# A change to a kernel

A Trainium2 kernel in raw Bass. Each change is traced through the code before it is run; then its result is given, and at the end why.

## The inputs

From the reference program:

~~~python
D_MODEL = 1024
BATCH = 1
SEQ = 512
DEPTH = 1
DEC_BATCH = 8
DEC_SEQ = 4
PAST_LEN = 4096
PAGE_SIZE = 128
HEAD_DIM = 64
MIX_WIDTH = D_MODEL
ML_WIDTH = D_MODEL // 4
ML_HEADS = ML_WIDTH // HEAD_DIM
ML_CHUNK = 64
LRU_WIDTH = D_MODEL // 4
LRU_BLOCKS = LRU_WIDTH // HEAD_DIM
LRU_C = 8.0
CONV_W = 4
NSA_WIDTH = MIX_WIDTH - ML_WIDTH - LRU_WIDTH
NSA_HEADS = NSA_WIDTH // HEAD_DIM
NSA_KV_HEADS = 2
NSA_REP = NSA_HEADS // NSA_KV_HEADS
NSA_KV_WIDTH = NSA_KV_HEADS * HEAD_DIM
CMP_BLK = 32
CMP_HID = 2 * HEAD_DIM
SLC_BLK = 64
N_SEL = 16
WINDOW = 512
WIN_QBLK = 128
SEL_QBLK = 128
FORCE_BONUS = 100.0
XA_HEADS = 4
XA_HEAD_DIM = 128
XA_INNER = XA_HEADS * XA_HEAD_DIM
N_MEM = 256
N_GROUPS = 4
EXP_PER_GROUP = 4
N_EXPERTS = N_GROUPS * EXP_PER_GROUP
EXP_FF = 256
TOP_FINE = 2
EPS = 1e-6
NEG = -1e30
IN_NAMES = ('ml_q', 'ml_k', 'ml_v', 'ml_o', 'ml_i', 'ml_f', 'lru_x', 'lru_g', 'nsa_q', 'k_cmp', 'v_cmp', 'k_slc', 'v_slc', 'k_win', 'v_win', 'nsa_gate')
~~~

The reference program's inputs, by name, type and shape:

~~~text
x_prompt: float32 [1, 512, 1024]
x_sample: float32 [8, 4, 1024]
cache_nsa_kv: float32 [1, 320, 128, 4, 2, 64]
state_nsa_win: float32 [1, 8, 512, 2, 2, 64]
state_mlstm_C: float32 [1, 8, 4, 64, 64]
state_mlstm_n: float32 [1, 8, 4, 64]
state_mlstm_m: float32 [1, 8, 4]
state_rglru_h: float32 [1, 8, 256]
state_rglru_conv: float32 [1, 8, 3, 256]
cache_mem_kv: float32 [1, 8, 256, 2, 4, 128]
page_table: int32 [8, 32]
mem_prompt: float32 [1, 256, 1024]
norm_mix: float32 [1, 1024]
w_in: float32 [1, 1024, 2848]
ml_i_bias: float32 [1, 4]
ml_f_bias: float32 [1, 4]
conv_w: float32 [1, 4, 256]
conv_b: float32 [1, 256]
lru_wa: float32 [1, 4, 64, 64]
lru_ba: float32 [1, 256]
lru_wx: float32 [1, 4, 64, 64]
lru_bx: float32 [1, 256]
lru_lambda: float32 [1, 256]
phi_w1: float32 [1, 2, 2048, 128]
phi_b1: float32 [1, 2, 128]
phi_w2: float32 [1, 2, 128, 64]
cmp_pos: float32 [1, 2, 32, 64]
mix_norm: float32 [1, 1024]
w_out: float32 [1, 1024, 1024]
norm_xa: float32 [1, 1024]
norm_mem: float32 [1, 1024]
xa_wq: float32 [1, 1024, 512]
xa_wkv: float32 [1, 1024, 1024]
xa_wo: float32 [1, 512, 1024]
norm_ffn: float32 [1, 1024]
router_gw: float32 [1, 1024, 4]
router_gb: float32 [1, 4]
router_ew: float32 [1, 1024, 16]
router_eb: float32 [1, 16]
exp_w_gate: float32 [1, 16, 1024, 256]
exp_w_up: float32 [1, 16, 1024, 256]
exp_w_down: float32 [1, 16, 256, 1024]
final_norm: float32 [1024]
~~~

## The kernel

This version passes the check below. Parts that the changes do not touch are left out, as marked.

~~~python
from contextlib import ExitStack
import numpy as np
import concourse.bass as bass
from concourse import mybir
F32 = mybir.dt.float32
I32 = mybir.dt.int32
F32R = mybir.dt.float32r
ALU = mybir.AluOpType
ACT = mybir.ActivationFunctionType
AX = mybir.AxisListType.X
P = 128
D = 1024
# ... lines 13 to 15 left out
TS = NB * ST
# ... lines 17 to 21 left out
PAGE, PAST = 128, 4096
NPB = PAST // PAGE
CT = PAST // 256
# ... lines 25 to 28 left out
NE, FF = 16, 256
NOV = (2 * NT) // (P + 1)
# ... lines 31 to 53 left out
def shape_constants():
# ... lines 55 to 108 left out
    past = (slope[:, None] * (np.arange(PAST)[None, :] - qpos[:, None])).astype(np.float32)
    past = past.reshape(32, 2, 2, 4, P, 2).transpose(3, 0, 1, 2, 5, 4).reshape(P, PAST // 4)
# ... lines 111 to 114 left out
    return c, prompt, past, heads
class Chain:
    def __init__(self, eng, sem, base=0):
        self.eng, self.sem, self.base, self.n = eng, sem, base, 0
    def step(self, ins):
        self.n += 1
        ins.then_inc(self.sem, 1)
        self.eng.wait_ge(self.sem, self.base + self.n)
# ... lines 123 to 134 left out
def build(nc, I, O, K):
    with ExitStack() as ctx:
        sem = Semaphores(nc)
# ... lines 138 to 177 left out
        def split_and_take(eng, n_turns, split_, take):
# ... lines 179 to 181 left out
            if n_turns > 1:
                with eng.Fori(1, n_turns) as it:
# ... lines 184 to 212 left out
        def output_here(eng, name, it, u):
            eng.wait_ge(w_done[u % 2], it * 2 + stage[name][0] // 2 + u // 2 + 1)
# ... lines 215 to 290 left out
        def store(eng, dst, src, scattered=False):
            stores[0] += 16
            return eng.dma_start(dst, src, allow_slow_non_contiguous=scattered).then_inc(out_dma, 16)
# ... lines 294 to 307 left out
        with ExitStack() as c1:
# ... lines 309 to 316 left out
            turned, turned_out = sem("turned"), sem("turned_out")
            tiles = [(P, xT, P * q) for q in range(QT)] + [(TS, xT, TP)] + [(P, mT, 0), (P, mT, P)]
            block = nc.Block()
            with block:
                @block.sync
                def _(sp):
                    sp.dma_start(cst[:, 0:P], K["const"][:, 0:P]).then_inc(const_here, 16)
# ... lines 324 to 326 left out
                    for n, src in enumerate(xs):
                        if n >= 2:
                            sp.wait_ge(turned, 2 * n - 2)
                        sp.dma_start(xtok[0:tiles[n][0], n % 2, :], src).then_inc(x_here[n % 2], 16)
                        if n == 1:
                            sp.dma_start(cst[:, P:NCST], K["const"][:, P:NCST]).then_inc(rest_here, 16)
# ... lines 333 to 373 left out
                def _(pe):
                    pe.wait_ge(const_here, 16)
                    n = 0
                    for j, (rows, _, _) in enumerate(tiles):
                        pe.wait_ge(x_here[j % 2], 16 * (j // 2 + 1))
                        for half in range(2):
# ... lines 380 to 385 left out
                            mm.then_inc(turned, 1)
# ... lines 387 to 389 left out
                    pe.transpose(work[n % 2][:, 0:V_END], vecs, ident[0:V_END, 0:V_END]).then_inc(turned, 1)
# ... lines 391 to 410 left out
                def _(dve):
                    n = 0
                    for rows, dst, at in tiles:
                        for half in range(2):
                            dve.wait_ge(turned, n + 1)
# ... lines 416 to 419 left out
                    dve.wait_ge(turned, n + 1)
# ... lines 421 to 462 left out
        with nc.Block() as block:
# ... lines 464 to 508 left out
            def copy_out(eng, par):
                for n, (srcs, rows, dst) in enumerate(groups):
                    if n % 2 == par:
                        eng.wait_ge(tok_turned, n + 1)
                        src = work[n % 4][0:rows, 0:P * len(srcs)].rearrange("p (k c) -> p k c", c=P)
                        ins = eng.activation(dst, src, ACT.Copy) if par == 0 else eng.tensor_copy(dst, src)
# ... lines 515 to 691 left out
        def load_phi1(sp, dst, kv, sem_):
            sp.dma_start(dst[:, :, :], I["phi_w1"][0, kv].rearrange("(c p) h -> p c h", p=P)).then_inc(sem_, 16)
        with ExitStack() as c4:
# ... lines 695 to 740 left out
            with nc.Block() as block:
                @block.sync
                def _(sp):
# ... lines 744 to 762 left out
                    load_phi1(sp, phi1k, 0, phi1_here)
# ... lines 764 to 1025 left out
                        if kt == 1:
                            dve.tensor_tensor(Cn[:, h, :, :], Cn[:, h, :, :],
                                              db[:, h, :].unsqueeze(2).to_broadcast([HD + 1, NB, HD]), ALU.mult)\
                                .then_inc(cn_scaled, 1)
                        if kt == 2:
                            dve.tensor_scalar(vws[:, h, 0:HD], toks[:, TV + k, o:o + HD], cols[0:TS, QT, 1, h:h + 1],
                                              None, ALU.mult)
                        if n == len(steps) - 1:
                            dve.tensor_copy(vw[:, :, :, HD], cols[:, 0:QT, 1, :])
                            dve.tensor_copy(vws[:, :, HD], cols[0:TS, QT, 1, :]).then_inc(vw_ready, 1)
                        if kt == QT - 1 and h % 2:
                            finish(h // 2)
                    def spread_keys(h):
                        k, o = h // 2, HD * (h % 2)
                        dve.tensor_tensor(KM[:, h % 2, :, :],
                                          toks[:, TK + k, o:o + HD].unsqueeze(1).to_broadcast([TS, NB, HD]),
                                          const("inb", TS).unsqueeze(2).to_broadcast([TS, NB, HD]), ALU.mult)\
                            .then_inc(km_ready, 1)
                    spread_keys(0)
                    spread_keys(1)
                    dve.wait_ge(cn_scaled, MLH)
                    for h in range(MLH):
                        dve.wait_ge(cn_mm, h + 1)
                        if h + 2 < MLH:
                            spread_keys(h + 2)
                        dve.scalar_tensor_tensor(out=Cn[:, h, :, :],
                                                 in0=work[1 + h % 2][0:HD + 1, :].rearrange("p (b d) -> p b d", b=NB),
                                                 scalar=HD ** -0.5, in1=Cn[:, h, :, :], op0=ALU.mult, op1=ALU.add)\
                            .then_inc(cn_out, 1)
                    dve.wait_ge(cp_mm, 1)
                    dve.tensor_scalar(Cp[:, :, :], work[3][0:HD + 1, 0:256].rearrange("p (h d) -> p h d", h=MLH),
                                      HD ** -0.5, None, ALU.mult).then_inc(cp_out, 1)
        sem.end_part()
        def turn_cmp(pe, raw, dst):
            for j in range(4):
                mm = pe.transpose(dst[:, P * j:P * j + P], raw[:, j, :, :].rearrange("p a d -> p (a d)"), ident)
            return mm
        def hidden(pe, w1, ZT, nblk, dst):
            for kv in range(2):
                for c in range(16):
                    mm = pe.matmul(dst[:, 2 * nblk * kv:2 * nblk * (kv + 1)], w1[kv][:, c, :],
                                   ZT[:, kv, c, :, :].rearrange("p g n -> p (g n)"), start=(c == 0), stop=(c == 15))
            return mm
        def load_phi(sp, w1, w2, sem_):
# ... lines 1070 to 1075 stand in the diff
        kcp = mixed.enter_context(nc.sbuf_tensor("kcp", [P, PCB], F32))
        vexp = mixed.enter_context(nc.sbuf_tensor("vexp", [P, REP, G, HD], F32))
        tab = mixed.enter_context(nc.sbuf_tensor("tab", [P, 8, TP], F32))
        tab_here, pg_here = sem("tab_here"), sem("pages_here")
        pages = stdt[0:1, 0:NB * NPB].bitcast(I32)
        with ExitStack() as c5:
            def t5(name, shape):
                return c5.enter_context(nc.sbuf_tensor(name, shape, F32))
            w1 = (phi1k, t5("w1p", [P, 16, P]))
            w2 = t5("w2p", [P, 3, P])
            NCOL = G * PCB + 1
            ZT = t5("ZTp", [P, 2, 16, NCOL])
            hid = t5("hid", [P, 2, G, PCB])
            hrep = t5("hrep", [P, G, REP, PCB])
            vrep = t5("vrep", [P, HD])
            qb_zero, scaled = sem("QB_zero"), sem("q_scaled")
            phi_here, w2_zero = sem("phi_here"), sem("w2_zero")
            z_mm, z_out, hb_ready, h_mm, h_ready, hrep_ready, kv_mm, vrep_ready = (
                sem(f"pcmp_{n}") for n in ("z_mm", "z_out", "hb", "h_mm", "h", "hrep", "kv_mm", "vrep"))
            with nc.Block() as block:
                @block.sync
                def _(sp):
                    sp.wait_ge(w2_zero, 1)
                    load_phi(sp, (None, w1[1]), w2, phi_here)
                    sp.dma_start(tab[:, :, :], K["prompt"]).then_inc(tab_here, 16)
                    sp.dma_start(pages[:, :], I["page_table"].rearrange("b n -> (b n)").rearrange("(a n) -> a n", a=1))\
                        .then_inc(pg_here, 16)
                @block.gpsimd
                def _(pool):
                    pool.memset(QB[:, :, :], 0.0).then_inc(qb_zero, 1)
                    pool.memset(w2[:, :, :], 0.0).then_inc(w2_zero, 1)
                @block.tensor
                def _(pe):
                    for j in range(2):
                        turn_cmp(pe, raw[:, j, :, :, :], work[j]).then_inc(z_mm, 1)
                    pe.transpose(work[2][:, 0:32], pos[:, :], ident[0:32, 0:32]).then_inc(z_mm, 1)
                    pe.wait_ge(phi_here, 64)
                    pe.wait_ge(z_out, 3)
                    for kv in range(2):
                        for c in range(16):
                            mm = pe.matmul(work[3][:, NCOL * kv:NCOL * kv + NCOL], w1[kv][:, c, :], ZT[:, kv, c, :],
                                           start=(c == 0), stop=(c == 15))
                    mm.then_inc(h_mm, 1)
                    pe.wait_ge(h_ready, 1)
                    for g in range(G):
                        mm = pe.matmul(work[1][:, 0:PCB], w2[:, g, :], hid[:, 0, g, :], start=(g == 0), stop=(g == 1))
                    mm.then_inc(kv_mm, 1)
                    pe.wait_ge(hrep_ready, 1)
                    for g in range(G):
                        mm = pe.matmul(work[2][HD * g:HD * g + HD, 0:HD], hrep[:, g, :, :].rearrange("p r n -> p (r n)"),
                                       w2[:, 2, 0:HD], start=True, stop=True)
# ... lines 1127 to 1320 left out
                        if n >= 4:
                            dve.wait_ge(pt_mm, n - 3)
                        c.step(dve.tensor_tensor_reduce(Pb[:, n % 4, 0:L], work[n % 4][:, 0:L],
                                                        tab[:, REP * g + r, TP - L:TP], 1.0, -3e38, ALU.add, ALU.max,
                                                        stat[:, n % 4, 0:1]))
                        dve.tensor_scalar(stat[:, n % 4, 1:2], stat[:, n % 4, 0:1], -1.0, None, ALU.mult)\
                            .then_inc(s_max, 1)
                    top(0)
                    top(1)
                    for n, (r, br, qt, g) in enumerate(steps6):
                        dve.wait_ge(p_exp, n + 1)
                        c.step(dve.reciprocal(stat[:, n % 4, 3:4], stat[:, n % 4, 2:3]))
                        h = 8 * (br + 1) + REP * g + r
                        dve.tensor_scalar(Pb[:, n % 4, 0:P * qt + P], Pb[:, n % 4, 0:P * qt + P], stat[:, n % 4, 3:4],
                                          gate_p[:, qt, h:h + 1], ALU.mult, ALU.mult).then_inc(d_ready, 1)
                        if n + 2 < len(steps6):
                            top(n + 2)
        mixed.close()
        with ExitStack() as c7:
            def t7(name, shape, dt=F32):
                return c7.enter_context(nc.sbuf_tensor(name, shape, dt))
            R = 32
            w1 = [t7(f"w1s{kv}", [P, 16, P]) for kv in range(2)]
            w2 = t7("w2s", [P, 3, P])
            past, masked = t7("past", [P, PAST // 4]), t7("masked", [P, PAST // 4])
            ss = t7("ss", [P, 2, 512])
            sw = t7("sw", [P, P])
            sn = t7("sn", [R, 2, TS])
            rawc = t7("rawc", [P, CT // 2, 2, 2, P])
            kv = t7("kv", [P, CT, 2, 2, P])
            rw = t7("rw", [P, 4, 2, P])
            ZT = t7("ZTs", [P, 2, 16, G, NCB])
            hid = t7("hids", [P, 2, G, NCB])
            kc = t7("kcs", [P, NCB])
            vc = t7("vcs", [NCB, P])
            KTb = t7("KTb", [P, 4, 512])
            PTs, PT0 = t7("PTs", [P, 2, 512]), t7("PT0", [P, 7 * R])
            pn = t7("pn", [R, NCB])
            sel = t7("sel", [R, 4, 65])
            top8 = t7("top8", [R, 2, 8])
            bnb = stdt[0:R, NB * NPB:NB * NPB + 2]
            st = t7("st", [R, 8])
            gm = t7("gm", [P, 12])
            blk = t7("blk", [P, 4, 4])
# ... lines 1365 to 1371 stand in the diff
            rw_here = sem("rw_here")
            z_mm, h_mm, h_ready, kc_mm, kc_out = (sem(f"s_{n}") for n in ("z_mm", "h_mm", "h", "kc_mm", "kc_out"))
            z_out = [sem(f"s_z_out{n}") for n in ("a", "v")]
            cs_mm, pn_exp, pn_sub, pn_ready, imp_mm, imp_out = (
                sem(f"s_{n}") for n in ("cs_mm", "pn_exp", "pn_sub", "pn", "imp_mm", "imp_out"))
            kt_mm, kt_out, sl_mm, sl_out = (
                sem(f"s_{n}") for n in ("kt_mm", "kt_out", "sl_mm", "sl_out"))
            m_ready, e_ready, pt_mm, pt_out, pt2_out, o_mm, o_ready, ot_mm, chain7 = (
                sem(f"s_{n}") for n in ("m", "e", "pt_mm", "pt_out", "pt2_out", "o_mm", "o", "ot_mm", "chain"))
            part_sub, part_exp = sem("s_part_sub"), sem("s_part_exp")
            NKT = CT // 2 + 1
            NO = 5
            def settled(dve, i=0):
                dve.memset(bnb[:, i:i + 1], 0.0)
            def settled_pe(pe, n=0, sem_=None, bank_=gemm_big[0]):
                ins = pe.transpose(bank_[:, 0:P], ident, ident)
                if n:
                    ins.then_inc(sem_, n)
            cache = I["cache_nsa_kv"][0].rearrange("n (p a) c g d -> n p a c (g d)", a=2)
            def page_numbers(eng_type, b, j):
                _, page = nc.values_load_multi_w_load_instructions(
                    pages[0:1, bass.ds(b * NPB + 2 * j, 16)], engines=[eng_type],
                    min_val=0,
                    max_val=I["cache_nsa_kv"].shape[1] - 1)
                return page
            def page_half(eng, dst, page, half, kinds):
                return eng.dma_start(dst[64 * half:64 * half + 64, :, :, :].rearrange("p a c n -> p a (c n)"),
                                    cache[bass.ds(page, 1), :, :, kinds, :].rearrange(
# ... lines 1400 to 1407 stand in the diff
                    if turned is not None:
                        eng.wait_ge(z_mm, turned + (j + 1))
                        eng.wait_ge(pg_here, 16)
                    for half in range(2):
                        page_half(eng, raw_slot(j), page[2 * (j % 8) + half], half, slice(0, 2)).then_inc(here(j), 16)
            early, late = range(CT // 2), range(CT // 2, CT)
            SP, POOL = mybir.EngineType.SP, mybir.EngineType.Pool
            COPIER = [0, 1, 0, 0, 1, 0, 0, 1, 0, 1, 0, 0, 1, 0, 1, 0]
            def o_at(br, rows=slice(0, P)):
                return work[3][rows, P * br:P * br + P]
            def group(j):
# ... lines 1419 to 1425 stand in the diff
                who = COPIER[j]
                eng.wait_ge(z_out[who], b * COPIER.count(who) + (COPIER[:j].count(who) + 1))
            def copy_z(copy, eng, b, tiles, who):
                for j in tiles:
                    if COPIER[j] != who:
                        continue
                    eng.wait_ge(z_mm, b * CT + (j + 1))
                    for g in range(G):
                        for a in range(2):
                            ins = copy(ZT[HD * a:HD * a + HD, :, :, g, 8 * j:8 * j + 8],
                                       z_bank(j)[HD * g:HD * g + HD, 256 * a:256 * a + 256].rearrange(
                                           "p (v n c) -> p v c n", v=2, c=16))
                    ins.then_inc(z_out[who], 1)
# ... lines 1439 to 1447 stand in the diff
                        sp.wait_ge(o_mm, b * NO + 1)
                        sp.dma_start(rw[:, :, :, :], I["state_nsa_win"][0, bass.ds(b, 1)].rearrange(
                            "b (c p) v g d -> p (b c) v (g d)", p=P)).then_inc(rw_here, 16)
                        for j in range(CT):
                            sp.wait_ge(o_mm, b * NO + (2 + j // 4))
# ... lines 1453 to 1458 stand in the diff
                def _(pool):
                    pool.memset(w2[:, :, :], 0.0).then_inc(s_w2z, 1)
                    pool.wait_ge(pg_here, 16)
                    load_raw(pool, POOL, lambda j: rawc_here[j], 0, early, None)
# ... lines 1463 to 1473 stand in the diff
                                pe.wait_ge(rawc_here[j], b * 32 + 32)
                            elif b == 0:
                                pe.wait_ge(raw0_here[j - CT // 2], 32)
                            else:
                                pe.wait_ge(rawc_here[j], b * 32)
                            if j >= 2:
                                copied(pe, b, j - 2)
# ... lines 1481 to 1495 stand in the diff
                        if b:
                            pe.wait_ge(pt2_out, b)
                        for g in range(G):
                            pe.matmul(gemm_big[0][:, 0:NCB], w2[:, g, :], hid[:, 0, g, :], start=(g == 0), stop=(g == 1))
                        for g in range(G):
                            mm = pe.matmul(gemm_big[0][:, P + HD * g:P + HD * g + HD], hid[:, 1, g, :], w2[:, 2, 0:HD],
                                           start=True, stop=True)
                        mm.then_inc(kc_mm, 1)
                    def compressed_scores(b):
                        pe.wait_ge(kc_out, b + 1)
                        if b:
                            pe.wait_ge(sl_out, b * 3)
                        pe.matmul(gemm_big[1][0:R, 0:NCB], QB[:, b, :], kc[:, :], start=True, stop=True)
                        for i, new in enumerate((ksn, kwn)):
                            mm = pe.matmul(gemm_big[1][0:R, P * (2 + i):P * (2 + i) + TS], QB[:, b, :], new[:, :],
                                           start=True, stop=True)
                        mm.then_inc(cs_mm, 1)
                    def importance(b):
                        pe.wait_ge(pn_ready, b + 1)
                        pe.matmul(gemm_big[1][0:R, P:2 * P], const("grp", R), pn[:, :], start=True, stop=True)\
                            .then_inc(imp_mm, 1)
                    def keys(b, n):
                        if n:
                            pe.wait_ge(kv_here[n - 1], b * 64 + 64)
                        else:
                            pe.wait_ge(rw_here, b * 16 + 16)
                        if n >= 2:
                            pe.wait_ge(kt_out, b * NKT + n - 1)
                        elif b:
                            pe.wait_ge(kt_out, b * NKT)
                        if n < 2 and b + 1 < NB:
                            copied(pe, b + 1, AHEAD - 2 + n)
                        for i in range(4):
                            src = kv[:, 2 * n - 2 + i // 2, i % 2, 0, :] if n else rw[:, i, 0, :]
                            mm = pe.transpose(gemm_small[n % 2][:, P * i:P * i + P], src, ident)
                        mm.then_inc(kt_mm, 1)
                    def window_scores(b):
                        pe.wait_ge(kt_out, b * NKT + 1)
                        pe.wait_ge(imp_out, b + 1)
                        for i in range(4):
                            mm = pe.matmul(gemm_big[1][group(i), 0:P], QB[:, b, :], KTb[:, 3, P * i:P * i + P],
                                           start=True, stop=True)
                        mm.then_inc(sl_mm, 1)
                    def scores(b, h):
                        pe.wait_ge(kt_out, b * NKT + 5 + 4 * h)
                        if h:
                            pe.wait_ge(sl_out, b * 3 + 1)
                        for j in range(4):
                            mm = pe.matmul(gemm_big[h][group(j), :], QB[:, b, :], KTb[:, j, :], start=True, stop=True)
                        mm.then_inc(sl_mm, 1)
                    def turn_new(b):
                        pe.wait_ge(e_ready, b * 2 + 2)
                        pe.transpose(work[0][:, 0:P], sw[:, :], ident)
                        pe.transpose(work[0][:, P:P + R], pn[:, :], ident[0:R, 0:R])
                        for i in range(2):
                            mm = pe.transpose(work[0][0:TS, P + R * (i + 1):P + R * (i + 2)], sn[:, i, :],
                                              ident[0:R, 0:R])
                        mm.then_inc(pt_mm, 1)
                    def turn(b, h):
                        bank_ = (work[1], gemm_big[0])[h]
                        for i in range(4):
                            mm = pe.transpose(bank_[:, P * i:P * i + P], ss[:, h, P * i:P * i + P], ident)
                        mm.then_inc(pt_mm, 1)
                    def values_new(b):
                        pe.wait_ge(pt_out, b * 2 + 1)
                        for i in range(4):
                            pe.matmul(o_at(1, group(i)), PT0[:, R * i:R * i + R], rw[:, i, 1, :],
                                      start=True, stop=(i > 0))
                        pe.matmul(o_at(1, group(0)), PT0[0:TS, P + 2 * R:P + 3 * R], vnew[:, 1, :],
                                  start=False, stop=True)
                        pe.matmul(o_at(2, group(0)), PT0[:, P:P + R], vc[:, :], start=True, stop=True)
                        pe.matmul(o_at(0, group(0)), PT0[0:TS, P + R:P + 2 * R], vnew[:, 0, :],
                                  start=True, stop=False).then_inc(o_mm, 1)
                    def values(b, h, u):
                        if h == 0:
                            pe.wait_ge(pt_out, b * 2 + 2)
                        else:
                            pe.wait_ge(pt2_out, b + 1)
                        for a in range(2):
                            for j in range(4):
                                at = P * (2 * u + a) + R * j
                                mm = pe.matmul(o_at(0, group(j)), PTs[:, h, at:at + R], kv[:, 8 * h + 4 * u + j, a, 1, :],
                                               start=(h + u + a == 0 and j > 0), stop=(h + u + a == 3))
                        mm.then_inc(o_mm, 1)
                    def turn_out(b):
                        pe.wait_ge(o_ready, b + 1)
                        pe.matmul(work[3][:, 3 * P:3 * P + R], Os[:, :], const("fold"), start=True, stop=True)\
# ... lines 1583 to 1590 stand in the diff
                    compressed_scores(0)
                    keys(0, 1)
                    importance(0)
                    for b in range(NB):
                        more = b + 1 < NB
                        ahead = range(AHEAD) if b + 2 < NB else ()
                        window_scores(b)
                        for n in range(2, NKT):
                            keys(b, n)
                            if more:
                                turn_raw(b + 1, with_step(n))
                            if n == 3 and b:
# ... lines 1603 to 1616 stand in the diff
                            compressed_keys(b + 1)
                        values(b, 0, 1)
                        turn_raw(b + 2, ahead[0:1])
                        if more:
                            compressed_scores(b + 1)
                        values(b, 1, 0)
                        turn_raw(b + 2, ahead[1:2])
                        values(b, 1, 1)
                        if more:
                            importance(b + 1)
                        turn_raw(b + 2, ahead[2:4])
                        if more:
                            keys(b + 1, 0)
                            keys(b + 1, 1)
                    turn_out(NB - 1)
                @block.scalar
                def _(act):
                    def copy(dst, src):
                        return act.activation(dst, src, ACT.Copy)
                    def compressed(b):
                        act.wait_ge(h_mm, b + 1)
                        for kv_ in range(2):
                            ins = act.activation(hid[:, kv_, :, :].rearrange("p g n -> p (g n)"),
                                                 work[2][:, 256 * kv_:256 * kv_ + 256], ACT.Gelu_apprx_tanh,
                                                 bias=hb[:, kv_:kv_ + 1])
                        ins.then_inc(h_ready, 1)
                        act.wait_ge(kc_mm, b + 1)
                        act.activation(kc[:, :], gemm_big[0][:, 0:NCB], ACT.Copy)
                        if b:
                            act.wait_ge(o_mm, b * NO + 1)
                        act.activation(vc[:, :], gemm_big[0][:, P:2 * P], ACT.Copy).then_inc(kc_out, 1)
                        act.wait_ge(pn_sub, b + 1)
                        act.activation(pn[:, :], pn[:, :], ACT.Exp, bias=st[:, 1:2], accum_out=st[:, 2:3])\
                            .then_inc(pn_exp, 1)
                    def keys_out(b, n):
                        act.wait_ge(kt_mm, b * NKT + n + 1)
                        if n >= 5:
                            act.wait_ge(sl_mm, b * 3 + 2)
                        elif n >= 2:
                            act.wait_ge(sl_mm, b * 3 + 1)
                        elif b:
                            act.wait_ge(sl_mm, b * 3)
                        if n:
                            j, u = 2 * ((n - 1) % 2), (n - 1) // 2 % 2
                            act.activation(KTb[:, j:j + 2, 256 * u:256 * u + 256],
                                           gemm_small[n % 2][:, :].rearrange("q (j k) -> q j k", j=2),
                                           ACT.Copy).then_inc(kt_out, 1)
                        else:
                            act.activation(KTb[:, 3, :], gemm_small[0][:, :], ACT.Copy).then_inc(kt_out, 1)
                    copy_z(copy, act, 0, range(CT), 0)
                    copy_z(copy, act, 1, range(AHEAD), 0)
                    compressed(0)
                    keys_out(0, 0)
                    keys_out(0, 1)
                    for b in range(NB):
                        more = b + 1 < NB
                        ahead = range(AHEAD) if b + 2 < NB else ()
                        for n in range(2, NKT):
                            keys_out(b, n)
                            if n == 4:
                                act.wait_ge(m_ready, b * 2 + 1)
                                act.activation(sw[:, :], sw[:, :], ACT.Exp, bias=gm[:, 9:10], accum_out=gm[:, 7:8])
                                act.activation(sn[:, 1, :], sn[:, 1, :], ACT.Exp, bias=gm[0:R, 9:10],
                                               accum_out=st[:, 7:8]).then_inc(e_ready, 1)
                            if more:
                                copy_z(copy, act, b + 1, with_step(n), 0)
                        act.wait_ge(m_ready, b * 2 + 2)
                        act.activation(sn[:, 0, :], sn[:, 0, :], ACT.Exp, bias=gm[0:R, 8:9], accum_out=st[:, 6:7])
                        act.activation(ss[:, :, :], ss[:, :, :], ACT.Exp, bias=gm[:, 8:9], accum_out=gm[:, 6:7])\
                            .then_inc(e_ready, 1)
                        act.wait_ge(part_sub, b + 1)
                        act.activation(part[:, :, :], part[:, :, :], ACT.Exp).then_inc(part_exp, 1)
                        act.wait_ge(pt_mm, b * 3 + 3)
                        act.wait_ge(o_mm, b * NO + NO)
                        act.activation(PTs[:, 1, :], gemm_big[0][:, :], ACT.Copy).then_inc(pt2_out, 1)
                        if more:
                            compressed(b + 1)
                            copy_z(copy, act, b + 2, ahead, 0)
                            keys_out(b + 1, 0)
                            keys_out(b + 1, 1)
                @block.vector
                def _(dve):
                    c = Chain(dve, chain7)
                    def compressed_scores(b):
                        dve.wait_ge(cs_mm, b + 1)
                        if b:
                            dve.wait_ge(pt_mm, b * 3 - 2)
                        settled(dve)
                        c.step(dve.tensor_tensor_reduce(pn[:, :], gemm_big[1][0:R, 0:NCB], const("bcmp", R), 1.0, -3e38,
                                                        ALU.add, ALU.max, st[:, 0:1]))
                        dve.tensor_scalar(st[:, 1:2], st[:, 0:1], -1.0, None, ALU.mult).then_inc(pn_sub, 1)
                        settled(dve)
                        for i in range(2):
                            ins = dve.tensor_tensor_reduce(
                                sn[:, i, :], gemm_big[1][0:R, P * (2 + i):P * (2 + i) + TS],
                                const("bnew", R)[:, TS * b:TS * b + TS], 1.0, -3e38, ALU.add, ALU.max,
                                st[:, 4 + i:5 + i])
                        c.step(ins)
                    def normalize(b):
                        dve.wait_ge(pn_exp, b + 1)
                        c.step(dve.reciprocal(st[:, 3:4], st[:, 2:3]))
                        dve.tensor_scalar(pn[:, :], pn[:, :], st[:, 3:4], None, ALU.mult).then_inc(pn_ready, 1)
                    def select(b):
                        dve.wait_ge(imp_mm, b + 1)
                        two = gemm_big[1][0:R, P:2 * P].rearrange("p (n a) -> p n a", a=2)
                        c.step(dve.tensor_copy(sel[:, 3, 0:64], two[:, :, 1]))
                        dve.tensor_tensor(sel[:, 0, 0:64], two[:, :, 0], sel[:, 3, 0:64], ALU.add).then_inc(imp_out, 1)
                        dve.wait_ge(imp_out, b + 1)
                        c.step(dve.memset(sel[:, 0, 64:65], 0.0))
                        c.step(dve.tensor_tensor(sel[:, 0, :], sel[:, 0, :], const("bonus", R), ALU.add))
                    def select_top(i):
                        settled(dve)
                        c.step(dve.max(top8[:, i, :], sel[:, i, :]))
# ... lines 1730 to 1738 left out
                    def mask_table():
                        for a in range(2):
                            ins = dve.tensor_tensor(
                                masked[:, :].rearrange("p (n a q k) -> p n a q k", a=2, q=4, k=32)[:, :, a, :, :],
                                past[:, :].rearrange("p (n a q k) -> p n a q k", a=2, q=4, k=32)[:, :, a, :, :],
# ... lines 1744 to 1767 left out
                    def turned(b, n):
# ... lines 1769 to 1811 left out
                    copy_z(dve.tensor_copy, dve, 0, range(CT), 1)
                    copy_z(dve.tensor_copy, dve, 1, range(AHEAD), 1)
# ... lines 1814 to 1819 left out
                    dve.wait_ge(c7_const, 16)
                    for b in range(NB):
                        more = b + 1 < NB
                        ahead = range(AHEAD) if b + 2 < NB else ()
                        window_out(b)
                        for n in range(2, NKT):
                            if more:
                                copy_z(dve.tensor_copy, dve, b + 1, with_step(n), 1)
# ... lines 1828 to 1838 left out
                        turned(b, 0)
                        turned(b, 1)
                        scales(b)
                        if more:
                            compressed_scores(b + 1)
                            normalize(b + 1)
                        copy_z(dve.tensor_copy, dve, b + 2, ahead, 1)
                        if more:
# ... lines 1847 to 1857 left out
        with ExitStack() as c8:
# ... lines 1859 to 1873 left out
            with nc.Block() as block:
                @block.sync
                def _(sp):
                    sp.dma_start(heads[:, :], K["heads"]).then_inc(heads_here, 16)
# ... lines 1878 to 2216 left out
        with ExitStack() as c11:
# ... lines 2218 to 2238 left out
            late = t11("late", [P, NOV, NE])
# ... lines 2240 to 2248 left out
            tk_mm, tk_out, hot_ready, rank_mm, row_ready, late_ready, slots_ready = (
                sem(f"d_{n}") for n in ("tk_mm", "tk_out", "hot", "rank", "row", "late", "slots"))
# ... lines 2251 to 2262 left out
            with nc.Block() as block:
                @block.sync
                def _(sp):
                    sp.dma_start(slot_cst[:, :], K["const"][:, NCST:NCONST]).then_inc(slot_cst_here, 16)
# ... lines 2267 to 2418 left out
                def _(act):
# ... lines 2420 to 2433 left out
                    def turned(n):
# ... lines 2435 to 2442 left out
                    turned(0)
                    for n in range(NSL):
# ... lines 2445 to 2448 left out
                        if n + 1 < NSL:
                            turned(n + 1)
# ... lines 2451 to 2462 left out
                def _(dve):
# ... lines 2464 to 2538 left out
                    c.step(dve.tensor_tensor(late[:, :, :], over_slots(upto), sidx, ALU.is_le))
                    c.step(dve.tensor_reduce(expert_, late[:, :, :], AX, ALU.add))
                    c.step(dve.tensor_tensor(before_, over_slots(e1[:, 3, :]), sidx, ALU.is_le))
                    c.step(dve.tensor_tensor(mine_, before_, late[:, :, :], ALU.subtract))
# ... lines 2543 to 2563 left out
                    def turned(n):
# ... lines 2565 to 2576 left out
                    turned(0)
                    for n in range(NSL):
# ... lines 2579 to 2585 left out
                        if n + 1 < NSL:
                            turned(n + 1)
# ... lines 2588 to 2623 left out
def kernel(**inputs):
# ... lines 2625 to 2628 left out
    for name, a in inputs.items():
        a = np.ascontiguousarray(a)
        arrays[f"in_{name}"] = a
        ins[name] = nc.dram_tensor(f"in_{name}", a.shape, mybir.dt.from_np(a.dtype), kind="ExternalInput").ap()
    consts = {}
    for name, a in zip(("const", "prompt", "past", "heads"), shape_constants()):
        a = np.ascontiguousarray(a)
        arrays[f"shape_{name}"] = a
        consts[name] = nc.dram_tensor(f"shape_{name}", a.shape, F32, kind="ExternalInput").ap()
    outs = {}
    for name, shape in _OUTS:
        outs[name] = nc.dram_tensor(f"out_{name}", shape, F32, kind="ExternalOutput").ap()
# ... lines 2641 to 2643 left out
~~~

## The check

Each version is built for the chip and then run in the instruction-level simulator with its race detector on. The run must end, and the outputs must be finite and agree with the reference within bounds. A version can fail by a data race, a semaphore race, a deadlock, NaN or inf, wrong values, a read of memory that it has not written, or a refusal by the build. The simulator fills memory that was never written with NaN and refuses most reads of bytes that still belong to an earlier tile.

## Change 1, to the kernel above

~~~diff
--- before.py
+++ after.py
@@ -1070,6 +1070,8 @@
             for kv in range(2):
                 if w1[kv] is not None:
                     load_phi1(sp, w1[kv], kv, sem_)
+            load_phi2(sp, w2, sem_)
+        def load_phi2(sp, w2, sem_):
             sp.dma_start(w2[:, 0, 0:HD], I["phi_w2"][0, 0]).then_inc(sem_, 16)
             sp.dma_start(w2[:, 1, HD:P], I["phi_w2"][0, 0]).then_inc(sem_, 16)
             sp.dma_start(w2[:, 2, 0:HD], I["phi_w2"][0, 1]).then_inc(sem_, 16)
@@ -1365,7 +1367,8 @@
             pile, part, pile2 = t7("pile", [R, 4, 4]), t7("part", [R, 4, 2]), t7("pile2", [R, 8])
             Os = t7("Os", [P, P])
             rawc2 = ring[:, :, :, :].rearrange("p u k n -> p (u k n)").rearrange("p (j a c n) -> p j a c n", a=2, c=2, n=P)
-            c7_const, s_w2z, s_w2 = sem("past_here"), sem("w2s_zero"), sem("phis_here")
+            c7_const, s_w2z, s_w2 = sem("past_here"), sem("w2s_zero"), sem("w2s_here")
+            s_w1 = [sem(f"w1s_here{n}") for n in range(2)]
             rawc_here = [sem(f"rawc_here{j}") for j in range(CT)]
             raw0_here = [sem(f"raw0_here{j}") for j in range(CT // 2)]
             kv_here = [sem(f"kv_here{j}") for j in range(CT // 2)]
@@ -1400,8 +1403,8 @@
                                         "n p a c m -> p (n a) (c m)"))
             def raw_slot(j):
                 return rawc[:, j, :, :, :] if j < CT // 2 else rawc2[:, j - CT // 2, :, :, :]
-            def load_raw(eng, kind, here, b, tiles, turned, scored=None):
-                page = page_numbers(kind, b, tiles[0])
+            def load_raw(eng, kind, here, b, tiles, turned, scored=None, page=None):
+                page = page or page_numbers(kind, b, tiles[0])
                 if scored is not None:
                     eng.wait_ge(sl_mm, scored)
                 for j in tiles:
@@ -1419,7 +1422,9 @@
                 return slice(R * j, R * j + R)
             AHEAD = 4
             def with_step(n):
-                return range(AHEAD + 12 * (n - 2) // 7, AHEAD + 12 * (n - 1) // 7)
+                return range(AHEAD + 3 * (n - 2), AHEAD + 3 * (n - 1)) if n <= 5 else ()
+            def with_hidden(n):
+                return range(5 * (n - 5), 5 * (n - 4) if n < 8 else 16)
             def z_bank(j):
                 return gemm_small[j % 2] if j < AHEAD else work[j % 2]
             def copied(eng, b, j):
@@ -1439,9 +1444,7 @@
             with nc.Block() as block:
                 @block.sync
                 def _(sp):
-                    sp.dma_start(past[:, :], K["past"]).then_inc(c7_const, 16)
-                    sp.wait_ge(s_w2z, 1)
-                    load_phi(sp, w1, w2, s_w2)
+                    load_phi1(sp, w1[0], 0, s_w1[0])
                     sp.wait_ge(pg_here, 16)
                     def load_kv(b):
                         page = page_numbers(SP, b, 0) + page_numbers(SP, b, CT // 2)
@@ -1453,6 +1456,10 @@
                             for half in range(2):
                                 page_half(sp, kv[:, j, :, :, :], page[2 * j + half], half, slice(2, 4)).then_inc(kv_here[j // 2], 16)
                     load_raw(sp, SP, lambda j: raw0_here[j - CT // 2], 0, late, None)
+                    load_phi1(sp, w1[1], 1, s_w1[1])
+                    sp.wait_ge(s_w2z, 1)
+                    load_phi2(sp, w2, s_w2)
+                    sp.dma_start(past[:, :], K["past"]).then_inc(c7_const, 16)
                     with sp.Fori(0, NB) as b:
                         load_kv(b)
                 @block.gpsimd
@@ -1463,11 +1470,11 @@
                     load_raw(pool, POOL, lambda j: rawc_here[j], 1, early, 0)
                     load_raw(pool, POOL, lambda j: rawc_here[j], 1, late, 0)
                     with pool.Fori(0, NB - 2) as b:
-                        load_raw(pool, POOL, lambda j: rawc_here[j], b + 2, early, b * CT + CT, b * 3 + 2)
-                        load_raw(pool, POOL, lambda j: rawc_here[j], b + 2, late, b * CT + CT)
+                        page = [page_numbers(POOL, b + 2, CT // 2 * i) for i in range(2)]
+                        load_raw(pool, POOL, lambda j: rawc_here[j], b + 2, early, b * CT + CT, b * 3 + 2, page[0])
+                        load_raw(pool, POOL, lambda j: rawc_here[j], b + 2, late, b * CT + CT, None, page[1])
                 @block.tensor
                 def _(pe):
-                    pe.wait_ge(s_w2, 80)
                     def turn_raw(b, tiles):
                         for j in tiles:
                             if j in early:
@@ -1481,15 +1488,15 @@
                             for i in range(4):
                                 mm = pe.transpose(z_bank(j)[:, P * i:P * i + P], raw_slot(j)[:, i // 2, i % 2, :], ident)
                             mm.then_inc(z_mm, 1)
-                    def hide(b, kv_):
-                        if kv_ == 0:
+                    def hide(b, kv_, cs=range(16)):
+                        if kv_ == 0 and cs[0] == 0:
                             for who in range(2):
                                 pe.wait_ge(z_out[who], b * COPIER.count(who) + COPIER.count(who))
-                        for c in range(16):
+                        for c in cs:
                             mm = pe.matmul(work[2][:, 256 * kv_:256 * kv_ + 256], w1[kv_][:, c, :],
                                            ZT[:, kv_, c, :, :].rearrange("p g n -> p (g n)"),
                                            start=(c == 0), stop=(c == 15))
-                        if kv_ == 1:
+                        if kv_ == 1 and cs[-1] == 15:
                             mm.then_inc(h_mm, 1)
                     def compressed_keys(b):
                         pe.wait_ge(h_ready, b + 1)
@@ -1583,8 +1590,11 @@
                             .then_inc(ot_mm, 1)
                     settled_pe(pe, NO, o_mm)
                     turn_raw(0, range(CT))
+                    pe.wait_ge(s_w1[0], 16)
                     hide(0, 0)
+                    pe.wait_ge(s_w1[1], 16)
                     hide(0, 1)
+                    pe.wait_ge(s_w2, 48)
                     turn_raw(1, range(AHEAD))
                     compressed_keys(0)
                     keys(0, 0)
@@ -1603,14 +1613,16 @@
                                 turn_out(b - 1)
                             if n == 5:
                                 scores(b, 0)
+                            if more and n >= 5:
+                                hide(b + 1, 0, with_hidden(n))
                         scores(b, 1)
                         if more:
-                            hide(b + 1, 0)
+                            hide(b + 1, 1, range(8))
                         turn_new(b)
                         turn(b, 0)
                         turn(b, 1)
                         if more:
-                            hide(b + 1, 1)
+                            hide(b + 1, 1, range(8, 16))
                         values_new(b)
                         values(b, 0, 0)
                         if more:
~~~

### Trace

1. Hunks in order.
 - `load_phi2` is split out of `load_phi`: three w2 DMAs, 48 counts.
 - `s_w2` is renamed and `s_w1` (two semaphores) is added.
 - `load_raw` takes an optional `page`.
 - `with_step` now yields three tiles for each of n=2..5 and nothing later; `with_hidden` is new.
 - SP order becomes w1[0], raw late, w1[1], w2, past, then the kv loop.
 - Pool reads both page lists at the top of its loop.
 - PE loses `pe.wait_ge(s_w2, 80)`, and `hide` takes a range `cs`.
 - PE start gets waits on `s_w1[0]`, `s_w1[1]` and `s_w2`.
 - In the PE batch loop, `hide(b+1, 0)` moves into n=5..8 (bank work[2]) and `hide(b+1, 1)` is cut into 0..7 and 8..15.

2. Loading counts. `load_phi` in c5 still issues one w1 DMA and three w2 DMAs, so 64 matches `pe.wait_ge(phi_here, 64)`. In c7, each `s_w1` gets 16 from one `load_phi1`, and `s_w2` gets 48. First reads: `hide(0, 0)` reads w1[0] after `s_w1[0]` 16, `hide(0, 1)` reads w1[1] after `s_w1[1]` 16, and `compressed_keys(0)` reads w2 after 48. The zero fill of w2 precedes its DMAs through `sp.wait_ge(s_w2z, 1)`. The transposes that now precede these waits read only raw slots and ident. Each is covered.

3. `past` is loaded later. The vector engine has `dve.wait_ge(c7_const, 16)` before its batch loop. SP reaches that DMA after waiting only on `pg_here` and `s_w2z`, neither of which depends on c7's PE. No cycle starts here. Lines 1814 to 1819 are left out, so a use of `past` there cannot be examined.

4. Page lists on Pool. With CT=16, the offsets are `2*0` and `2*8`, the same values as `tiles[0]` of early and late. `page[2 * (j % 8) + half]` indexes 0..15. The table itself is static after `pool.wait_ge(pg_here, 16)`. Thirty-two page values are live at once, the number that `load_kv` already keeps on SP. Whether Pool has room for them is not settled by printed code; nothing shows a refusal.

5. Chunk ranges. NKT = 9, so n runs 2..8. `with_hidden` gives 0..4, 5..9, 10..14 and 15, so all 16 c values occur once. start falls at c=0 and stop at 15. For kv 1, ranges 0..7 and 8..15 give one `h_mm` increment, at `cs[-1] == 15`. The wait sits at kv 0, `cs[0] == 0`, which is n=5.

6. Could the open accumulation in work[2] be disturbed? Between its pieces PE writes gemm_small (keys), gemm_big (scores), and later work[0], work[1] and gemm_big[0] (turns). The PSUM page says a starting matmul clears bits only in its own bank and quadrants. The kv 0 group is complete before kv 1 starts in the same bank. Its previous reader, ACT's `compressed(b)`, is ordered by `pe.wait_ge(h_ready, b + 1)` in `compressed_keys`. The accumulation survives.

7. `with_step` by hand. New: n=2 gives 4,5,6; n=3 gives 7,8,9; n=4 gives 10,11,12; n=5 gives 13,14,15. Old: n=2 gave 4; n=3 gave 5,6; n=4 gave 7,8; n=5 gave 9; n=6 gave 10,11; n=7 gave 12,13; n=8 gave 14,15. `turn_raw` also contains `if j >= 2: copied(pe, b, j - 2)`, so a tile needs the copy of the tile two before it. Does every such copy come from a step that the other engine can reach?

8. Take b=0, copying for batch 1. COPIER's zeros are at tiles 0,2,3,5,6,8,10,11,13,15, ten per batch, all on ACT. After batch 0, z_out[0] is 10. ACT's n=2..4 steps plus the tiles ahead bring it through tiles 0,2,3,5,6,8,10,11, which is 18.

9. PE at n=5 runs `keys(0, 5)`, then `turn_raw(1, range(13, 16))`, and only then `if n == 5: scores(b, 0)`. Tile 13 needs tile 11's copy (ACT, step 4), value 18: reachable if step 4's `m_ready` arrives. Tile 14 needs tile 12's copy, made by the vector engine in its n=4 step. Tile 15 needs `copied(pe, 1, 13)`: who = COPIER[13] = 0, and the value is 10 + 8 + 1 = 19. So PE waits for z_out[0] >= 19, which only ACT's copy of tile 13 supplies.

10. Where does ACT copy tile 13? In its n=5 step, with `keys_out(b, n)` first and `copy_z(copy, act, b + 1, with_step(n), 0)` after it. `keys_out(0, 5)` waits for kt_mm >= 6, which `keys(0, 5)` supplies, and then, through `if n >= 5`, for sl_mm >= 2.

11. Who raises sl_mm to 2? `window_scores(0)` gives 1. The second increment is at the end of `scores(0, 0)`, which stands after `turn_raw` in PE's program order. PE is held inside that `turn_raw` at tile 15. No other printed line increments sl_mm, and the hidden lines named are mostly the vector engine's, whose counterpart is sl_out. So PE waits for ACT's tile 13, ACT waits for PE's `scores(0, 0)`, and neither can go on.

12. Can queues break the cycle? Semaphore waits stand in each engine's stream before the blocked instruction, and the TensorE page says that only weight loads are pulled ahead while matmuls stay in program order. `scores(0, 0)` cannot pass the wait. The old split put only tile 9 at n=5, needing tile 7 from the vector engine's n=4 step; tiles from 10 on were turned after `scores`. That ordering had no such edge.

13. Remaining places. The new z_out wait in `hide(1, 0)` comes after `scores(0, 0)` and would have been reachable. turn_new and turn reuse work[0] and work[1] after that same wait, so their tile copies would be complete. Nothing earlier in the stream gives a race or an unwritten read.

14. Weighing. The cycle in steps 9 to 11 is met in the first batch and does not depend on timing, since each wait's only producer stands behind the other wait. It outranks the unseen register question of step 4. The forecast is a hang.

Verdict before the run: it deadlocks (chance of passing: 3 in 100).

### Result

The version deadlocked.

~~~text
DeadlockException: Deadlock detected!
simulate(): machine quiescent with 50 timeline(s) still parked — deadlock:
  core 0 I-14522: parked on SemWait { wait: SyncWait { sync_type: semaphore, id: 212, ant_name: Some("s_o_mm"), wait_mode: sem_ge_reg, wait_value: None, wait_reg: Some("SP_tmp_4539") }, receive_overhead_ns: 0 }
  core 0 I-14686: parked on SemWait { wait: SyncWait { sync_type: semaphore, id: 205, ant_name: Some("s_sl_mm"), wait_mode: sem_ge_reg, wait_value: None, wait_reg: Some("Pool_tmp_5819") }, receive_overhead_ns: 8 }
  core 0 I-6327: parked on SemWait { wait: SyncWait { sync_type: semaphore, id: 195, ant_name: Some("s_z_outa"), wait_mode: sem_ge_imm, wait_value: Some(19), wait_reg: None }, receive_overhead_ns: 29 }
[cut]
~~~

## Trying a fix

Steps 9 to 11 hold: the park on `s_z_outa` at 19 is PE's wait for tile 13's copy, and Pool's on `s_sl_mm` lacks the same `scores(0, 0)`. That call must precede tiles 13 to 15; moving it keeps the new tile and chunk split. The message is cut.

~~~diff
--- before.py
+++ after.py
@@ -1608,10 +1608,10 @@
                         for n in range(2, NKT):
                             keys(b, n)
+                            if n == 5:
+                                scores(b, 0)
                             if more:
                                 turn_raw(b + 1, with_step(n))
                             if n == 3 and b:
                                 turn_out(b - 1)
-                            if n == 5:
-                                scores(b, 0)
                             if more and n >= 5:
                                 hide(b + 1, 0, with_hidden(n))
~~~

`scores(b, 0)` needs only `kt_out` at `b * NKT + 5`, which ACT's step 4 raises before its `m_ready` wait. ACT's step 5 can then copy tile 13, so tile 15 and `hide(b + 1, 0)` become reachable. The reached value 18 shows that step 4 completes. Counts and banks stay as they were. The remaining risk is a race or a vector-engine wait in left-out lines that the deadlock hid; a pass is likely. Chance of passing: 85 in 100.

The patched version passed the check.

The run confirms that the new order ends and agrees with the reference; it was not run on a chip. The patch cures the cycle and keeps the new split. It gives up turning tiles 13 and 14 ahead of `scores(b, 0)`. The cause's "must precede tiles 13 to 15" is too strong: only tile 15's `copied` wait needs it. The forecast's 18 is inferred from PE's order, not printed.

## Why change 1 failed

The rule comes from the code: a wait can pass only if its producer does not stand behind a wait that needs it in turn. Before the change, PE turned only tile 9 at n=5 ahead of `scores(b, 0)`, and `copied` then asked for tile 7, copied by the vector engine in its n=4 step. Tiles 10 to 15 came after `scores`. The TensorE page keeps matmuls in program order, so a chip would hang too (not run).

The trace in hindsight. The forecast of a hang was right. Steps 9 to 11 decided it. Step 11's "the hidden lines named are mostly the vector engine's" rests on left-out lines, and step 9 left the `m_ready` wait open; for batch 0, PE's wait for 19 shows that it was passed, because PE had to see tile 11's copy first. Step 6 wrongly counts the scores among the writes between pieces of an open group: `scores(b, 0)` precedes the first piece for kv 0, and `scores(b, 1)` stands between the two groups. Its conclusion does not depend on that. Step 4's doubt about thirty-two page values is settled: the build accepted them. The left-out lines before `c7_const` in step 3 remain unseen, and the patched version passed with that order unchanged.

To carry over. When work is redistributed over the steps of a loop that two engines run in step, find for each moved item the increment that its wait needs and the waits that stand before that increment on the other engine. Check that no increment which those waits need stands behind the item's own wait, directly or through further waits.
